# A change to a kernel

A Trainium2 kernel in Tile for eight cores. Each change is traced through the code before it is run; then its result is given, and at the end why.

## The reference

~~~python
import jax, jax.numpy as jnp
from jax import lax
import numpy as np
D_MODEL = 1024
BATCH = 1
SEQ = 2048
DEPTH = 1
D_MIX = D_MODEL
D_LRU = D_MIX // 2
LRU_HEADS = 8
LRU_HEAD_DIM = D_LRU // LRU_HEADS
LRU_CONV = 4
LRU_C = 8.0
D_POOL = D_MIX - D_LRU
POOL_WINDOWS = (2, 4, 8, 16)
POOL_GROUPS = len(POOL_WINDOWS)
POOL_GROUP_DIM = D_POOL // POOL_GROUPS
D_IN = 2 * D_LRU + D_POOL
D_FF = 3 * D_MODEL
FFN_CONV = 3
D_PLE = 256
EPS = 1e-6
kernel_name = 'hybrid_rglru_pool_block'
def rms_norm(x, g):
    xf = x.astype(jnp.float32)
    y = xf * lax.rsqrt(jnp.mean(xf * xf, axis=-1, keepdims=True) + EPS)
    return (y * g.astype(jnp.float32)).astype(x.dtype)
def causal_dwconv(x, w, b):
    k, c = w.shape
    y = lax.conv_general_dilated(x, w[:, None, :].astype(x.dtype), window_strides=(1,),
                                 padding=[(k - 1, 0)],
                                 dimension_numbers=('NWC', 'WIO', 'NWC'),
                                 feature_group_count=c)
    return y + b.astype(x.dtype)
def _lin_rec_combine(c1, c2):
    a1, b1 = c1
    a2, b2 = c2
    return a1 * a2, a2 * b1 + b2
def rg_lru(x, w_a, b_a, w_x, b_x, lam):
    bsz, s, _ = x.shape
    xf = x.astype(jnp.float32)
    xh = xf.reshape(bsz, s, LRU_HEADS, LRU_HEAD_DIM)
    r = jax.nn.sigmoid(jnp.einsum('bshi,hij->bshj', xh, w_a.astype(jnp.float32)).reshape(bsz, s, D_LRU) + b_a.astype(jnp.float32))
    i = jax.nn.sigmoid(jnp.einsum('bshi,hij->bshj', xh, w_x.astype(jnp.float32)).reshape(bsz, s, D_LRU) + b_x.astype(jnp.float32))
    log_a = -LRU_C * r * jax.nn.softplus(-lam.astype(jnp.float32))
    a = jnp.exp(log_a)
    mult = jnp.sqrt(-jnp.expm1(2.0 * log_a))
    _, h = lax.associative_scan(_lin_rec_combine, (a, mult * (i * xf)), axis=1)
    return h.astype(x.dtype)
def multiscale_pool(x, w_pool, b_pool, pool_scale):
    bsz, s, _ = x.shape
    xg = x.astype(jnp.float32).reshape(bsz, s, POOL_GROUPS, POOL_GROUP_DIM)
    cs = jnp.cumsum(xg, axis=1)
    count = jnp.arange(1, s + 1, dtype=jnp.float32)[None, :, None]
    outs = []
    for g, w in enumerate(POOL_WINDOWS):
        c = cs[:, :, g]
        lag = jnp.pad(c, ((0, 0), (w, 0), (0, 0)))[:, :s]
        mean = (c - lag) / jnp.minimum(count, float(w))
        outs.append(mean - xg[:, :, g])
    pooled = jnp.stack(outs, axis=2)
    y = jnp.einsum('bsgc,gcd->bsgd', pooled, w_pool.astype(jnp.float32)).reshape(bsz, s, D_POOL)
    y = (y + b_pool.astype(jnp.float32)) * pool_scale.astype(jnp.float32)
    return y.astype(x.dtype)
def setup_float32(seed: int = 0) -> dict:
    key = jax.random.key(0)
    ks = jax.random.split(key, 26)
    f32 = jnp.float32
    def nrm(k, shape, fan_in):
        return jax.random.normal(k, shape, f32) * (fan_in ** -0.5)
    def gain(k, shape):
        return 1.0 + 0.05 * jax.random.normal(k, shape, f32)
    def small(k, shape):
        return 0.02 * jax.random.normal(k, shape, f32)
    a_target = jax.random.uniform(ks[9], (DEPTH, D_LRU), f32, 0.9, 0.999)
    base = a_target ** (1.0 / LRU_C)
    lam = jnp.log(base) - jnp.log1p(-base)
    return {
        'x': jax.random.normal(ks[0], (BATCH, SEQ, D_MODEL), f32),
        'p': jax.random.normal(ks[1], (DEPTH, BATCH, SEQ, D_PLE), f32),
        'g_mix': gain(ks[2], (DEPTH, D_MODEL)),
        'w_in': nrm(ks[3], (DEPTH, D_MODEL, D_IN), D_MODEL),
        'w_conv_lru': nrm(ks[4], (DEPTH, LRU_CONV, D_LRU), LRU_CONV),
        'b_conv_lru': small(ks[5], (DEPTH, D_LRU)),
        'w_a': nrm(ks[6], (DEPTH, LRU_HEADS, LRU_HEAD_DIM, LRU_HEAD_DIM), LRU_HEAD_DIM),
        'b_a': small(ks[7], (DEPTH, D_LRU)),
        'w_x': nrm(ks[8], (DEPTH, LRU_HEADS, LRU_HEAD_DIM, LRU_HEAD_DIM), LRU_HEAD_DIM),
        'b_x': small(ks[10], (DEPTH, D_LRU)),
        'lam': lam,
        'w_pool': nrm(ks[11], (DEPTH, POOL_GROUPS, POOL_GROUP_DIM, POOL_GROUP_DIM), POOL_GROUP_DIM),
        'b_pool': small(ks[12], (DEPTH, D_POOL)),
        'pool_scale': gain(ks[13], (DEPTH, D_POOL)),
        'w_out': nrm(ks[14], (DEPTH, D_MIX, D_MODEL), D_MIX),
        'g_ffn': gain(ks[15], (DEPTH, D_MODEL)),
        'w_up': nrm(ks[16], (DEPTH, D_MODEL, 2 * D_FF), D_MODEL),
        'w_conv_ffn': nrm(ks[17], (DEPTH, FFN_CONV, 2 * D_FF), FFN_CONV),
        'b_conv_ffn': small(ks[18], (DEPTH, 2 * D_FF)),
        'w_down': nrm(ks[19], (DEPTH, D_FF, D_MODEL), D_FF),
        'g_ple': gain(ks[20], (DEPTH, D_MODEL)),
        'w_ple_gate': nrm(ks[21], (DEPTH, D_MODEL, D_MODEL), D_MODEL),
        'b_ple_gate': small(ks[22], (DEPTH, D_MODEL)),
        'w_ple_proj': nrm(ks[23], (DEPTH, D_PLE, D_MODEL), D_PLE),
        'g_final': gain(ks[24], (D_MODEL,)),
    }
def reference_float32(x, p, g_mix, w_in, w_conv_lru, b_conv_lru, w_a, b_a, w_x, b_x, lam,
              w_pool, b_pool, pool_scale, w_out, g_ffn, w_up, w_conv_ffn, b_conv_ffn,
              w_down, g_ple, w_ple_gate, b_ple_gate, w_ple_proj, g_final):
    h = x
    for i in range(DEPTH):
        u = rms_norm(h, g_mix[i])
        z = u @ w_in[i]
        z_lru = z[..., :D_LRU]
        z_gate = z[..., D_LRU:2 * D_LRU]
        z_pool = z[..., 2 * D_LRU:]
        xc = causal_dwconv(z_lru, w_conv_lru[i], b_conv_lru[i])
        y_lru = rg_lru(xc, w_a[i], b_a[i], w_x[i], b_x[i], lam[i]) * jax.nn.gelu(z_gate)
        y_pool = multiscale_pool(z_pool, w_pool[i], b_pool[i], pool_scale[i])
        h = h + jnp.concatenate([y_lru, y_pool], axis=-1) @ w_out[i]
        v = rms_norm(h, g_ffn[i])
        up = causal_dwconv(v @ w_up[i], w_conv_ffn[i], b_conv_ffn[i])
        gate = up[..., :D_FF]
        val = up[..., D_FF:]
        h = h + (jax.nn.gelu(gate) * val) @ w_down[i]
        q = rms_norm(h, g_ple[i])
        h = h + jax.nn.sigmoid(q @ w_ple_gate[i] + b_ple_gate[i]) * (p[i] @ w_ple_proj[i])
    return rms_norm(h, g_final)
_drawn_inputs = setup_float32
def setup_float32(seed=0):
    import zlib
    import numpy as np
    out = dict(_drawn_inputs(seed))
    spreads = {}
    factors = {'b_a': 36.713,
     'b_x': 28.019,
     'b_pool': 4.837,
     'b_conv_ffn': 4.577,
     'g_ple': 8.0,
     'b_ple_gate': 47.963}
    for name, (base, spread) in spreads.items():
        noise = np.random.default_rng([zlib.crc32(name.encode()), seed]).standard_normal(out[name].shape)
        drawn = base * np.exp(spread * noise) if base else spread * noise
        out[name] = __import__('jax').numpy.asarray(drawn.astype(out[name].dtype))
    for name, factor in factors.items():
        out[name] = (out[name] * factor).astype(out[name].dtype)
    return out
def setup_inputs():
    return {k: jnp.asarray(v).astype(jnp.bfloat16) for k, v in setup_float32(0).items()}
def reference(**inputs):
    out = reference_float32(**{k: v.astype(jnp.float32) for k, v in inputs.items()})
    return jax.tree.map(lambda v: v.astype(jnp.bfloat16), out)
~~~

## The kernel

This version passes the check below. Lines that stand in the diff are not repeated here, as marked.

~~~python
from contextlib import ExitStack
import numpy as np
from concourse import bass, mybir
from concourse.libnrt import (PhysicalAddress, get_dma_mask_from_physical,
                              logical_to_physical_core_id)
from concourse.masks import make_identity
AF = mybir.ActivationFunctionType
ALU = mybir.AluOpType
F32 = mybir.dt.float32
BF16 = mybir.dt.bfloat16
ET = mybir.EngineType
ALL = ("core_a", "core_b", "hbm")
P = 128
D = 1024
T = 256
HF = 2
J = T + HF
HX = 18
NX = T + HX
W = 512
KD = D // P
FF = 3072
NP = FF // P
EPS = 1e-6
GROUPS = [list(range(8))]
WINDOWS = (2, 4, 8, 16)
def input_shard_spec():
    return {"p": (None, None, ALL, None)}
def _core_tables():
    t = np.zeros((8, 64 + 64 + 80), np.float32)
    for c in range(8):
        t[c, 0] = 1.0 if c > 0 else 0.0
        m = np.array([1.0 if r < c else 0.0 for r in range(8)], np.float32)
        t[c, 8:40] = np.tile(m, 4)
        t[c, 40:72] = np.tile(1.0 - m, 4)
        for g, w in enumerate(WINDOWS):
            for j in range(HX):
                tok = c * T - HF + j
                t[c, 80 + g * HX + j] = w / min(max(tok, 0) + 1, w)
    return t
def kernel(tc, ins, outs):
    nc = tc.nc
    out = outs[0]
    x = ins["x"]
    act = nc.scalar.activation
    dve = nc.vector
    pool = nc.gpsimd
    mm = nc.tensor.matmul
    pid = nc.sync.partition_id()
    tab_np = _core_tables()
    NT = tab_np.shape[1]
    tab_d = nc.inline_tensor(tab_np, name="core_tab")
    with ExitStack() as es:
# ... lines 54 to 63 stand in the diff
            for h in range(parts):
                nc.sync.dma_start(
                    out=t[:, :, h * n:(h + 1) * n],
# ... lines 67 to 129 stand in the diff
        junk = mx.tile([P, D], BF16, name="junk")
        junk2 = mx.tile([P, D], BF16, name="junk2", tag="j2")
# ... lines 132 to 145 stand in the diff
            for h in range(2):
                k = 2 * kk + h
                sl = slice(k * P, (k + 1) * P)
                mm(pt_[:, h, HX:HX + P], xo[:, 0, sl], dgr[:, 0, :], start=True, stop=True,
# ... lines 150 to 205 stand in the diff
        zl = mx.tile([P, 4, NL], BF16, name="zl")
        xcb = mx.tile([P, 4, J], BF16, name="xcb")
        tg = mx.tile([P, 4, 2, J], F32, name="tg")
        vv = mx.tile([P, 4, J], F32, name="vv")
        vs = mx.tile([P, 4], F32, name="vs")
        av = mx.tile([P, 4, J], F32, name="av")
        a2 = mx.tile([P, 4, J], F32, name="a2")
        tt = mx.tile([P, 4, J], F32, name="tt", tag="tt")
        hh = mx.tile([P, 4, J], F32, name="hh")
        pp = mx.tile([P, 4, J], F32, name="pp")
        zp = mx.tile([P, 4, NZ], BF16, name="zp")
# ... lines 217 to 228 stand in the diff
                c = 2 * pr + h
                for k in range(4):
# ... lines 231 to 279 stand in the diff
            cc.remote_dma_broadcast_einops(
# ... lines 281 to 345 stand in the diff
        ch = mx.tile([P, 4, 8], F32, name="ch")
        co = mx.tile([P, 4, 8], F32, name="co")
        ev = every[:].rearrange("p r (c t) -> p t c r", t=2)
        flat = lambda t: t.rearrange("p c r -> p (c r)")
        mk = tab[:, 8:40].rearrange("p (c r) -> p c r", r=8)
        dve.tensor_tensor(ca[:], ev[:, 0], mk, ALU.mult)
        dve.tensor_tensor(ch[:], ev[:, 1], mk, ALU.mult)
        dve.tensor_tensor(flat(ca[:]), flat(ca[:]), tab[:, 40:72], ALU.add)
        dve.memset(ca[:, :, 0:1], 0.0)
        dve.tensor_tensor_scan(flat(co[:]), flat(ca[:]), flat(ch[:]), 0.0, ALU.mult, ALU.add)
# ... lines 356 to 361 stand in the diff
        sq = mx.tile([P, KD, J], BF16, name="sq", tag="dgc")
        hps = []
# ... lines 364 to 405 stand in the diff
        def fbias(i):
            return cf1[:, 48 + i:49 + i]
        mxs.close()
        fp = es.enter_context(tc.sbuf_pool(name="fp", bufs=1, reuse_waits="tile"))
        hF = fp.tile([P, NP, T], BF16, name="hF")
        w_up, w_down = ins["w_up"][0], ins["w_down"][0]
        bg_bc = cst.tile([P, D], BF16, name="bg_bc")
# ... lines 413 to 427 stand in the diff
                wg = wchunk(w_up, i // 4, "wg")
                wv_ = wchunk(w_up, 6 + i // 4, "wv")
                t = wd.tile([P, 4, D], BF16, name="wdn", tag="wdn")
# ... lines 431 to 441 stand in the diff
                t = fp.tile([P, T], F32, name="t", tag=f"t{half}", bufs=3)
                act(t[:], u[:, 2:2 + T], AF.Identity, scale=tap(2, ti), bias=fbias(ti))
                for k in (1, 0):
                    dve.scalar_tensor_tensor(t[:], u[:, k:k + T], tap(k, ti), t[:], ALU.mult, ALU.add)
                tl.append(t)
            act(tl[0][:], tl[0][:], AF.Gelu_apprx_tanh)
            dve.tensor_tensor(hF[:, i, :], tl[0][:], tl[1][:], ALU.mult)
# ... lines 449 to 454 stand in the diff
        nc.sync.dma_start(out=gf_bc[:], in_=ins["g_final"][None, :].partition_broadcast(P))
        for k in range(KD):
            for c in range(2):
                pool.tensor_scalar(wple[c][:, k, :], wple[c][:, k, :], cb_("g_ple", k), 1.0, ALU.mult, ALU.mult)
        for s_ in range(4):
            og.append(wp.tile([P, KD, W], BF16, name=f"og{s_}", tag="w"))
        st2 = fp.tile([P, 2, 16], F32, name="st2")
        ple = {}
        def norm_col(a, src, dst):
            lo, n = src
            t = st2[:, a, 14:15]
# ... lines 466 to 495 stand in the diff
            gp = ple[a, "gp"]
            nsub = D // width
            for j in range(nsub):
                lo = j * width
# ... lines 500 to 507 stand in the diff
                mm(h2, ident[:], lt[:, :width], start=False, stop=True, skip_group_check=True)
                act(jk[:, :width], h2, AF.Square, scale=1.0 / 32, accum_out=st2[:, a, 5 + j:6 + j])
# ... lines 510 to 519 stand in the diff
            s_ = 2 * a + n
            dst = og[s_]
            for arm in tc.SwitchCoreId([ET.Pool], n=128):
                r = arm.logical % 8
                phys = [logical_to_physical_core_id(arm.logical - r + q_, arm.node_id_4, trn_type="TRN2")
                        for q_ in range(8)]
                pa = PhysicalAddress.from_phys(phys[0], node_id=arm.node_id_4)
                cc.remote_dma(dst[:, r, :], fo[:], remote_sem=cc.sems[s_],
                              dma_engine_mask=get_dma_mask_from_physical(phys[r], phys[0]),
                              pid=pa.pnc, routing_id=pa.rid)
                if r == 0:
                    total = sum(get_dma_mask_from_physical(f, phys[0]).bit_count() for f in phys)
                    cc.wait_inc(cc.sems[s_], total, acquire=[dst[:]])
            view = out[0].rearrange("(r a p) f -> a p r f", r=8, a=2)[a][:, :, n * W:(n + 1) * W]
            with tc.If(pid == 0):
                nc.sync.dma_start(out=view, in_=dst[:])
        with tc.collective(replica_groups=GROUPS, shared_outs=[t[:] for t in og], sems=4) as cc:
            for i in range(NP - LAG, NP):
                for n in range(2):
                    down(0, i, n * W, W)
            for n in range(2):
                ple_part(0, n, n * W, W)
            norm_col(0, (0, 2), 4)
            for i in range(8):
                down(1, i, 0, W)
            ple_tr(0, 0, D)
            for i in range(8, NP):
                down(1, i, 0, W)
            ple_mm(0, range(KD))
            ple_part(1, 0, 0, W)
            for i in range(NP):
                down(1, i, W, 256)
            ple_out(0, W, cc)
            ple_tr(1, 0, W)
            ple_part(1, 1, W, 256)
            for i in range(12):
                down(1, i, W + 256, 256)
            ple_tr(1, W, 256)
            for i in range(12, NP):
                down(1, i, W + 256, 256)
            ple_part(1, 2, W + 256, 256)
            ple_mm(1, range(6))
            ple_tr(1, W + 256, 256)
            ple_mm(1, range(6, KD))
            norm_col(1, (0, 3), 4)
            ple_out(1, 256, cc)
~~~

## The check

Each version is built for the chip and then run in the instruction-level simulator with its race detector on. The run must end, and the outputs must be finite and agree with the reference within bounds. A version can fail by a data race, a semaphore race, a deadlock, NaN or inf, wrong values, a read of memory that it has not written, or a refusal by the build. The simulator fills memory that was never written with NaN and refuses most reads of bytes that still belong to an earlier tile. Tile gives a tile its slot at its first write; tiles of one tag take their slots in the order in which the code first writes them, while other ready work may be reordered; a deadlock over slots is found when the kernel is built.

## Change 1, to the kernel above

~~~diff
--- before.py
+++ after.py
@@ -54,10 +54,12 @@
         cst = es.enter_context(tc.sbuf_pool(name="cst", bufs=1))
         wp = es.enter_context(tc.sbuf_pool(name="wp", bufs=7))
         wd = es.enter_context(tc.sbuf_pool(name="wd", bufs=6))
-        ps = es.enter_context(tc.psum_pool(name="ps", bufs=4))
         es.enter_context(tc.manual_schedule(engines={ET.PE}))
+        front = ExitStack()
+        psa = front.enter_context(tc.psum_pool(name="psa", bufs=4))
+        front.enter_context(tc.manual_schedule(engines={ET.Activation, ET.DVE, ET.Pool}))
         def bank2(name, dt=F32):
-            return ps.tile([P, 2, W if dt == F32 else 2 * W], dt, name=name, tag="bk")
+            return psa.tile([P, 2, W if dt == F32 else 2 * W], dt, name=name, tag="bk2")
         def wchunk(src2d, c, name, parts=1):
             t = wp.tile([P, KD, W], BF16, name=name, tag="w")
             n = W // parts
@@ -67,63 +69,72 @@
                     in_=src2d[:, c * W + h * n:c * W + (h + 1) * n].rearrange("(k p) f -> p k f", p=P))
             return t
         xo = cst.tile([P, 2, D], BF16, name="xo")
-        xh = cst.tile([HX, D], BF16, name="xh")
+        xh = cst.tile([P, D], BF16, name="xh")
         tab = cst.tile([P, NT], F32, name="tab")
+        wab = cst.tile([P, 2, 4, P], BF16, name="wab")
+        stA = cst.tile([P, P], BF16, name="stA")
+        stB = cst.tile([P, P], BF16, name="stB")
+        warm = cst.tile([P, W], BF16, name="warm")
+        dve.memset(warm[:], 0.0)
+        dve.memset(stA[:], 0.0)
+        dve.memset(xh[:], 0.0)
+        dve.memset(wab[:], 0.0)
+        ident = cst.tile([P, P], BF16, name="ident")
+        make_identity(nc, ident[:])
         for a in range(2):
             nc.sync.dma_start(out=xo[:, a, :], in_=x[0, bass.ds(pid * T + a * P, P), :])
         hoff = (pid + 7) % 8 * T + (T - HX)
-        nc.sync.dma_start(out=xh[:], in_=x[0, bass.ds(hoff, HX), :])
+        nc.sync.dma_start(out=xh[:HX], in_=x[0, bass.ds(hoff, HX), :])
         w_in = ins["w_in"][0]
         w_lru = wchunk(w_in, 0, "w_lru", 2)
         nc.sync.dma_start(
             out=tab[:], in_=tab_d[bass.ds(pid, 1), :].partition_broadcast(P))
-        def rows_of(eng, names, nm):
-            aps = [(k, ins[k][0].rearrange("k c -> (k c)") if len(ins[k].shape) == 3 else ins[k][0])
-                   for k in names]
-            n = sum(ap.shape[0] for _, ap in aps) // P
-            t = cst.tile([n, P], BF16, name=nm)
+        def rows_of(eng, names, t):
             r, at = 0, {}
-            for k, ap in aps:
+            for k in names:
+                ap = ins[k][0]
+                ap = ap.rearrange("k c -> (k c)") if len(ap.shape) == 2 else ap
                 m = ap.shape[0] // P
                 eng.dma_start(out=t[r:r + m, :], in_=ap.rearrange("(r c) -> r c", c=P))
                 at[k] = r
                 r += m
-            return t, at, n
-        stA, atA, nA = rows_of(nc.scalar, ("g_mix", "w_conv_lru", "b_conv_lru", "b_a", "b_x", "lam"), "stA")
-        ident = cst.tile([P, P], BF16, name="ident")
-        make_identity(nc, ident[:])
-        wab = cst.tile([P, 2, 4, P], BF16, name="wab")
-        dve.memset(wab[:], 0.0)
+            return at, r
+        atA, nA = rows_of(nc.scalar, ("g_mix", "w_conv_lru", "b_conv_lru", "b_a", "b_x", "lam"), stA)
         for q, nm in enumerate(("w_a", "w_x")):
             wv = ins[nm][0].rearrange("(c two) i j -> two i c j", two=2)
             for h in range(2):
                 pool.dma_start(out=wab[h * 64:(h + 1) * 64, q, :, h * 64:(h + 1) * 64], in_=wv[h])
-        warm = cst.tile([P, W], BF16, name="warm")
-        dve.memset(warm[:], 0.0)
-        mean1 = cst.tile([P, P], BF16, name="mean1")
-        dve.memset(mean1[:], 1.0 / D)
-        mhalf = cst.tile([P, 1], F32, name="mhalf")
+        mhalf = cst.tile([P, 2], F32, name="mhalf")
         dve.memset(mhalf[:], -0.5)
         eps = cst.tile([P, 1], F32, name="eps")
         dve.memset(eps[:], EPS)
         dum = cst.tile([P, 1], F32, name="dum")
+        mean1 = cst.tile([P, P], BF16, name="mean1")
+        dve.memset(mean1[:], 1.0 / D)
         hid = cst.tile([P, P], BF16, name="hid")
         dve.tensor_scalar(hid[:], ident[:], 0.5, None, ALU.mult)
         wps = bank2("wps")
-        for i in range(10):
+        for i in range(17):
             mm(wps[:, 0, :], warm[:, :P], warm[:], start=True, stop=True)
         w_pl = wchunk(w_in, 2, "w_pl")
+        atB, nB = rows_of(nc.sync, ("b_pool", "pool_scale", "g_ffn", "g_ple"), stB)
+        wpool = cst.tile([P, 4, P], BF16, name="wpool")
+        nc.sync.dma_start(out=wpool[:], in_=ins["w_pool"][0].rearrange("g c d -> c g d"))
         w_gt = wchunk(w_in, 1, "w_gt")
-        w_out = [wchunk(ins["w_out"][0], c, f"w_out{c}") for c in range(2)]
+        w_out = [wchunk(ins["w_out"][0], c, f"w_out{c}") for c in (0, 1)]
+        stf = cst.tile([96, 2, P], BF16, name="stf")
+        wcf = ins["w_conv_ffn"][0].rearrange("k (r c) -> (k r) c", c=P)
+        nc.sync.dma_start(out=stf[0:96, 0, :], in_=wcf[0:96])
+        nc.sync.dma_start(out=stf[0:48, 1, :], in_=wcf[96:144])
+        nc.sync.dma_start(out=stf[48:96, 1, :], in_=ins["b_conv_ffn"][0].rearrange("(r c) -> r c", c=P))
+        ptok = cst.tile([P, 2, 256], BF16, name="ptok")
+        wproj = cst.tile([P, 2, D], BF16, name="wproj")
         def transpose_cols(src, n, name):
             pst = bank2("pst", BF16)
             nc.tensor.transpose(pst[:, 0, :n], src, ident[:n, :n])
             t = cst.tile([P, n], F32, name=name)
             dve.tensor_copy(t[:], pst[:, 0, :n])
             return t
-        colA = transpose_cols(stA[:], nA, "colA")
-        def ca_(nm, i=0, n=1):
-            return colA[:, atA[nm] + i:atA[nm] + i + n]
         mxs = ExitStack()
         mx = mxs.enter_context(tc.sbuf_pool(name="mx", bufs=1))
         stat = cst.tile([P, 8], F32, name="stat")
@@ -132,14 +143,20 @@
         act(junk[:], xo[:, 0, :], AF.Square, scale=1.0 / 32, accum_out=stat[:, 0:1])
         dve.scalar_tensor_tensor(junk2[:], xo[:, 1, :], 1.0 / D, xo[:, 1, :], ALU.mult, ALU.mult,
                                  accum_out=stat[:, 1:2])
-        act(junk[:HX], xh[:], AF.Square, scale=1.0 / 32, accum_out=stat[:HX, 2:3])
+        act(junk[:, :W], xh[:, :W], AF.Square, scale=1.0 / 32, accum_out=stat[:, 2:3])
+        dve.scalar_tensor_tensor(junk2[:, W:], xh[:, W:], 1.0 / D, xh[:, W:], ALU.mult, ALU.mult,
+                                 accum_out=stat[:, 3:4])
         dgr = mx.tile([P, 3, P], BF16, name="dgr")
-        for a in range(3):
-            n = HX if a == 2 else P
-            pool.tensor_scalar(stat[:n, 3 + a:4 + a], stat[:n, a:a + 1], EPS, 1.0, ALU.add, ALU.mult)
-            pool.tensor_tensor(stat[:n, 3 + a:4 + a], stat[:n, 3 + a:4 + a], mhalf[:n], ALU.pow)
-            dve.tensor_scalar(dgr[:n, a, :n], ident[:n, :n], stat[:n, 3 + a:4 + a],
-                              tab[:n, 0:1] if a == 2 else 1.0, ALU.mult, ALU.mult)
+        pool.tensor_scalar(stat[:, 4:6], stat[:, 0:2], EPS, 1.0, ALU.add, ALU.mult)
+        pool.tensor_tensor(stat[:, 4:6], stat[:, 4:6], mhalf[:], ALU.pow)
+        pool.tensor_scalar(stat[:, 6:7], stat[:, 2:3], stat[:, 3:4], EPS, ALU.add, ALU.add)
+        pool.tensor_tensor(stat[:, 6:7], stat[:, 6:7], mhalf[:, 0:1], ALU.pow)
+        colA = transpose_cols(stA[:], P, "colA")
+        def ca_(nm, i=0, n=1):
+            return colA[:, atA[nm] + i:atA[nm] + i + n]
+        for a in range(2):
+            dve.tensor_scalar(dgr[:, a, :], ident[:], stat[:, 4 + a:5 + a], None, ALU.mult)
+        dve.tensor_scalar(dgr[:, 2, :HX], ident[:, :HX], stat[:, 6:7], tab[:, 0:1], ALU.mult, ALU.mult)
         uT = mx.tile([P, KD, NX], BF16, name="uT", tag="uT")
         for kk in range(KD // 2):
             pt_ = bank2("ptr")
@@ -150,56 +167,44 @@
                    skip_group_check=True)
                 mm(pt_[:, h, HX + P:NX], xo[:, 1, sl], dgr[:, 1, :], start=False, stop=True,
                    skip_group_check=True)
-                mm(pt_[:, h, 0:HX], xh[:, sl], dgr[:HX, 2, :HX], start=False, stop=True,
+                mm(pt_[:, h, 0:HX], xh[:, sl], dgr[:, 2, :HX], start=False, stop=True,
                    skip_group_check=True)
-                if h:
-                    dve.tensor_scalar(uT[:, k, :], pt_[:, h, :NX], ca_("g_mix", k), None, ALU.mult)
-                else:
-                    act(uT[:, k, :], pt_[:, h, :NX], AF.Identity, scale=ca_("g_mix", k))
+            act(uT[:, 2 * kk, :], pt_[:, 0, :NX], AF.Identity, scale=ca_("g_mix", 2 * kk))
+            dve.tensor_scalar(uT[:, 2 * kk + 1, :], pt_[:, 1, :NX], ca_("g_mix", 2 * kk + 1), None, ALU.mult)
+        dgc = mx.tile([P, 4, 4, P], BF16, name="dgc", tag="dgc")
+        diag = [(lambda c=c, k=k: dve.tensor_scalar(
+            dgc[:, k, c, :], ident[:], ca_("w_conv_lru", 4 * k + c), 0.5, ALU.mult, ALU.mult))
+            for c in range(4) for k in range(4)]
         sm = cst.tile([P, 24, 4], F32, name="sm")
         lam = ca_("lam", 0, 4)
         neg, ab, e, d2, s, s2, q, sp, s4 = (sm[:, i, :] for i in range(9))
-        dve.tensor_scalar(neg, lam, -1.0, None, ALU.mult)
-        dve.tensor_tensor(ab, lam, neg, ALU.max)
-        act(e, ab, AF.Exp, scale=-1.0)
-        dve.tensor_scalar(d2, e, 2.0, None, ALU.add)
-        dve.reciprocal(d2, d2)
-        dve.tensor_tensor(s, e, d2, ALU.mult)
-        dve.tensor_tensor(s2, s, s, ALU.mult)
-        dve.tensor_scalar(q, s2, 1.0 / 13, None, ALU.mult)
-        for c in (11, 9, 7, 5, 3):
-            dve.scalar_tensor_tensor(q, q, 1.0 / c, s2, ALU.add, ALU.mult)
-        dve.scalar_tensor_tensor(q, q, 1.0, s, ALU.add, ALU.mult)
-        dve.tensor_scalar(sp, neg, 0.0, None, ALU.max)
-        dve.scalar_tensor_tensor(sp, q, 2.0, sp, ALU.mult, ALU.add)
-        dve.tensor_scalar(s4, sp, 4.0, None, ALU.mult)
-        dgc = mx.tile([P, 4, 4, P], BF16, name="dgc", tag="dgc")
-        for c in range(4):
-            for k in range(4):
-                pool.tensor_scalar(dgc[:, k, c, :], ident[:], ca_("w_conv_lru", 4 * k + c), 0.5,
-                                   ALU.mult, ALU.mult)
-        stB, atB, nB = rows_of(pool, ("g_ffn", "b_pool", "pool_scale", "g_ple"), "stB")
-        wpool = cst.tile([P, 4, P], BF16, name="wpool")
-        pool.dma_start(out=wpool[:], in_=ins["w_pool"][0].rearrange("g c d -> c g d"))
-        ptok = cst.tile([P, 2, 256], BF16, name="ptok")
-        pool.dma_start(out=ptok[:], in_=ins["p"][0, 0].rearrange("(a q) c -> q a c", q=P))
-        wproj = cst.tile([P, 2, D], BF16, name="wproj")
-        pool.dma_start(out=wproj[:], in_=ins["w_ple_proj"][0].rearrange("(k q) f -> q k f", q=P))
-        stf = cst.tile([96, 2, P], BF16, name="stf")
-        wcf = ins["w_conv_ffn"][0].rearrange("k (r c) -> (k r) c", c=P)
-        pool.dma_start(out=stf[0:96, 0, :], in_=wcf[0:96])
-        pool.dma_start(out=stf[0:48, 1, :], in_=wcf[96:144])
-        pool.dma_start(out=stf[48:96, 1, :], in_=ins["b_conv_ffn"][0].rearrange("(r c) -> r c", c=P))
+        soft = [lambda: dve.tensor_scalar(neg, lam, -1.0, None, ALU.mult),
+                lambda: dve.tensor_tensor(ab, lam, neg, ALU.max),
+                lambda: (act(e, ab, AF.Exp, scale=-1.0),
+                         dve.tensor_scalar(sp, neg, 0.0, None, ALU.max)),
+                lambda: None,
+                lambda: None,
+                lambda: dve.tensor_scalar(d2, e, 2.0, None, ALU.add),
+                lambda: dve.reciprocal(d2, d2),
+                lambda: dve.tensor_tensor(s, e, d2, ALU.mult),
+                lambda: dve.tensor_tensor(s2, s, s, ALU.mult),
+                lambda: dve.tensor_scalar(q, s2, 1.0 / 13, None, ALU.mult)]
+        for c_ in (11, 9, 7, 5, 3):
+            soft.append(lambda c_=c_: dve.scalar_tensor_tensor(q, q, 1.0 / c_, s2, ALU.add, ALU.mult))
+        soft += [lambda: dve.scalar_tensor_tensor(q, q, 1.0, s, ALU.add, ALU.mult),
+                 lambda: dve.scalar_tensor_tensor(sp, q, 2.0, sp, ALU.mult, ALU.add),
+                 lambda: dve.tensor_scalar(s4, sp, 4.0, None, ALU.mult)]
+        for i in range(max(len(diag), len(soft))):
+            if i < len(diag):
+                diag[i]()
+            if i < len(soft):
+                soft[i]()
         def bias_rows(dst, row):
-            mm(dst, stA[:], hid[:nA, row:row + 1].to_broadcast([nA, J]), start=False, stop=True)
-        def inproj2(w, pr, lo, name):
-            z = bank2(name)
-            for h in range(2):
-                c = 2 * pr + h
-                for k in range(KD):
-                    mm(z[:, h, :NX - lo], w[:, k, c * P:(c + 1) * P], uT[:, k, lo:],
-                       start=(k == 0), stop=(k == KD - 1))
-            return z
+            mm(dst, stA[:], hid[:, row:row + 1].to_broadcast([P, J]), start=False, stop=True)
+        def inproj(z, w, c, lo):
+            for k in range(KD):
+                mm(z[:, c % 2, :NX - lo], w[:, k, c * P:(c + 1) * P], uT[:, k, lo:],
+                   start=(k == 0), stop=(k == KD - 1))
         LZ = HX - HF - 3
         NL = NX - LZ
         NZ = NX - 1
@@ -217,12 +222,9 @@
         yT = mx.tile([P, KD, J], BF16, name="yT")
         mine = mx.tile([P, 4, 2], F32, name="mine")
         every = mx.tile([P, 8, 8], F32, name="every")
-        def lru_in(pr):
-            z = inproj2(w_lru, pr, LZ, "zl")
-            if pr:
-                dve.tensor_copy(zl[:, 2:4, :], z[:, :, :NL])
-            else:
-                act(zl[:, 0:2, :], z[:, :, :NL], AF.Identity)
+        zero = mx.tile([P, J], F32, name="zero")
+        wpa = cst.tile([P, 3, 4, P], BF16, name="wpa")
+        pool.memset(zero[:], 0.0)
         def lru_conv(pr):
             xc = bank2("xc")
             for h in range(2):
@@ -231,49 +233,84 @@
                     mm(xc[:, h, :J], dgc[:, k, c, :], zl[:, c, k:k + J], start=(k == 0), stop=False)
                 bias_rows(xc[:, h, :J], atA["b_conv_lru"] + c)
             act(xcb[:, 2 * pr:2 * pr + 2, :], xc[:, :, :J], AF.Identity)
-        def lru_gate(c):
+        def gate_mm(c):
             g = bank2("g")
-            for q, nm in enumerate(("b_a", "b_x")):
-                mm(g[:, q, :J], wab[:, q, c, :], xcb[:, c, :], start=True, stop=False)
-                bias_rows(g[:, q, :J], atA[nm] + c)
+            for q_, nm in enumerate(("b_a", "b_x")):
+                mm(g[:, q_, :J], wab[:, q_, c, :], xcb[:, c, :], start=True, stop=False)
+                bias_rows(g[:, q_, :J], atA[nm] + c)
+            return g
+        def gate_act(c, g):
             act(tg[:, c, :, :], g[:, :, :J], AF.Tanh)
             dve.scalar_tensor_tensor(vv[:, c, :], tg[:, c, 0, :], 1.0, s4[:, c:c + 1].to_broadcast([P, J]),
                                      ALU.add, ALU.mult, accum_out=vs[:, c:c + 1])
-        def lru_decay(pr):
+        def pr_(t, pr):
+            return t[:, 2 * pr:2 * pr + 2, :]
+        def gx(pr):
+            return tg[:, 2 * pr:2 * pr + 2, 1, :]
+        def pool_in(pr):
+            z = bank2("zp")
+            inproj(z, w_pl, 2 * pr, 1)
+            inproj(z, w_pl, 2 * pr + 1, 1)
+            return z
+        l1 = mx.tile([P, 4, NZ], BF16, name="l1", tag="l1")
+        l2 = mx.tile([P, 3, NZ], BF16, name="l2", tag="l2")
+        def pool_sums(pr):
             sl = slice(2 * pr, 2 * pr + 2)
-            act(tt[:, sl, :], vv[:, sl, :], AF.Tanh)
-            act(a2[:, sl, :], vv[:, sl, :], AF.Exp, scale=-2.0)
-            act(av[:, sl, :], vv[:, sl, :], AF.Exp, scale=-1.0)
-            gx = tg[:, sl, 1, :]
-            dve.scalar_tensor_tensor(gx, gx, 1.0, xcb[:, sl, :], ALU.add, ALU.mult)
-            dve.scalar_tensor_tensor(a2[:, sl, :], a2[:, sl, :], 1.0, tt[:, sl, :], ALU.add, ALU.mult)
-        def lru_scan(pr):
-            sl = slice(2 * pr, 2 * pr + 2)
-            gx = tg[:, sl, 1, :]
-            act(a2[:, sl, :], a2[:, sl, :], AF.Sqrt)
-            dve.tensor_tensor(gx, a2[:, sl, :], gx, ALU.mult)
-            dve.tensor_scalar(tg[:, sl, 1, 0:HF], tg[:, sl, 1, 0:HF], tab[:, 0:1], None, ALU.mult)
+            pool.tensor_tensor(l1[:, sl, 1:], zp[:, sl, 1:], zp[:, sl, :NZ - 1], ALU.add)
+            lo = max(2 * pr, 1)
+            pool.tensor_tensor(l2[:, lo - 1:2 * pr + 1, 3:], l1[:, lo:2 * pr + 2, 3:],
+                               l1[:, lo:2 * pr + 2, 1:NZ - 2], ALU.add)
+        z0 = bank2("zl")
+        inproj(z0, w_lru, 0, LZ)
+        inproj(z0, w_lru, 1, LZ)
+        act(pr_(zl, 0), z0[:, :, :NL], AF.Identity)
+        z1 = bank2("zl")
+        inproj(z1, w_lru, 2, LZ)
+        lru_conv(0)
+        inproj(z1, w_lru, 3, LZ)
+        dve.tensor_copy(pr_(zl, 1), z1[:, :, :NL])
+        g0 = gate_mm(0)
+        g1 = gate_mm(1)
+        gate_act(0, g0)
+        gate_act(1, g1)
+        lru_conv(1)
+        act(pr_(tt, 0), pr_(vv, 0), AF.Tanh)
+        zq0 = pool_in(0)
+        act(pr_(a2, 0), pr_(vv, 0), AF.Exp, scale=-2.0)
+        dve.scalar_tensor_tensor(gx(0), gx(0), 1.0, pr_(xcb, 0), ALU.add, ALU.mult)
+        g2 = gate_mm(2)
+        g3 = gate_mm(3)
+        gate_act(2, g2)
+        gate_act(3, g3)
+        dve.scalar_tensor_tensor(pr_(a2, 0), pr_(a2, 0), 1.0, pr_(tt, 0), ALU.add, ALU.mult)
+        dve.tensor_copy(pr_(zp, 0), zq0[:, :, :NZ])
+        act(pr_(tt, 1), pr_(vv, 1), AF.Tanh)
+        act(pr_(a2, 1), pr_(vv, 1), AF.Exp, scale=-2.0)
+        dve.scalar_tensor_tensor(gx(1), gx(1), 1.0, pr_(xcb, 1), ALU.add, ALU.mult)
+        dve.scalar_tensor_tensor(pr_(a2, 1), pr_(a2, 1), 1.0, pr_(tt, 1), ALU.add, ALU.mult)
+        dve.tensor_tensor(vs[:], vs[:], vv[:, :, T], ALU.subtract)
+        dve.tensor_tensor(vs[:], vs[:], vv[:, :, T + 1], ALU.subtract)
+        for g, w in enumerate(WINDOWS):
+            pool.tensor_scalar(wpa[:, 0, g, :], wpool[:, g, :], 1.0 / w, 1.0, ALU.mult, ALU.mult)
+            pool.tensor_scalar(wpa[:, 1, g, :], wpool[:, g, :], -1.0, 1.0, ALU.mult, ALU.mult)
+        pool_sums(0)
+        act(pr_(av, 0), pr_(vv, 0), AF.Exp, scale=-1.0)
+        act(pr_(av, 1), pr_(vv, 1), AF.Exp, scale=-1.0)
+        act(mine[:, :, 0], vs[:], AF.Exp, scale=-1.0)
+        zq1 = pool_in(1)
+        act(pr_(a2, 0), pr_(a2, 0), AF.Sqrt)
+        act(pr_(a2, 1), pr_(a2, 1), AF.Sqrt)
+        dve.tensor_copy(pr_(zp, 1), zq1[:, :, :NZ])
+        def p_scan(c):
+            dve.tensor_tensor_scan(pp[:, c, :], av[:, c, :], zero[:], 1.0, ALU.mult, ALU.add)
+        for pr in range(2):
+            if pr == 0:
+                p_scan(0)
+            dve.tensor_tensor(gx(pr), pr_(a2, pr), gx(pr), ALU.mult)
+            dve.tensor_scalar(gx(pr)[:, :, 0:HF], gx(pr)[:, :, 0:HF], tab[:, 0:1], None, ALU.mult)
             for c in (2 * pr, 2 * pr + 1):
                 dve.tensor_tensor_scan(hh[:, c, :], av[:, c, :], tg[:, c, 1, :], 0.0, ALU.mult, ALU.add)
-        def pool_in(pr):
-            z = inproj2(w_pl, pr, 1, "zp")
-            act(zp[:, 2 * pr:2 * pr + 2, :], z[:, :, :NZ], AF.Identity)
-        lru_in(0)
-        lru_in(1)
-        lru_conv(0)
-        pool_in(0)
-        lru_conv(1)
-        lru_gate(0)
-        lru_gate(1)
-        lru_gate(2)
-        lru_gate(3)
-        lru_decay(0)
-        lru_decay(1)
-        dve.tensor_tensor(vs[:], vs[:], vv[:, :, T], ALU.subtract)
-        dve.tensor_tensor(vs[:], vs[:], vv[:, :, T + 1], ALU.subtract)
-        act(mine[:, :, 0], vs[:], AF.Exp, scale=-1.0)
-        lru_scan(0)
-        lru_scan(1)
+        pool_sums(1)
         dve.tensor_copy(mine[:, :, 1], hh[:, :, T - 1])
         with tc.collective(replica_groups=GROUPS, shared_outs=[every[:]], sems=1) as cc:
             (recv,) = cc.sems
@@ -281,65 +318,52 @@
                 every[:], mine[:].rearrange("p a b -> p (a b)"), remote_sem=recv,
                 repeat="R p f -> S p R f")
             cc.wait_inc(recv, 16, acquire=[every[:]])
-        pool_in(1)
-        wpa = cst.tile([P, 2, 4, P], BF16, name="wpa")
-        for g, w in enumerate(WINDOWS):
-            pool.tensor_scalar(wpa[:, 0, g, :], wpool[:, g, :], 1.0 / w, 1.0, ALU.mult, ALU.mult)
-            pool.tensor_scalar(wpa[:, 1, g, :], wpool[:, g, :], -1.0, 1.0, ALU.mult, ALU.mult)
-        colB = transpose_cols(stB[:], nB, "colB")
+        zg = []
+        for pr in range(2):
+            z = bank2("zg")
+            inproj(z, w_gt, 2 * pr, HX - HF)
+            inproj(z, w_gt, 2 * pr + 1, HX - HF)
+            zg.append(z)
+        colB = transpose_cols(stB[:], P, "colB")
+        cf0 = transpose_cols(stf[:, 0, :], 96, "cf0")
+        cf1 = transpose_cols(stf[:, 1, :], 96, "cf1")
         def cb_(nm, i=0, n=1):
             return colB[:, atB[nm] + i:atB[nm] + i + n]
         bps = sm[:, 12, :]
         dve.tensor_tensor(bps, cb_("b_pool", 0, 4), cb_("pool_scale", 0, 4), ALU.mult)
+        p_scan(1)
+        gg = mx.tile([P, 4, J], F32, name="gg", tag="tt")
+        for pr in range(2):
+            act(pr_(gg, pr), zg[pr][:, :, :J], AF.Gelu_apprx_tanh)
         NS = NZ - J + HX
-        lv = mx.tile([P, 4, 4, NS], F32, name="lv", tag="j2")
+        o = NZ - J
+        l3 = mx.tile([P, 2, NS], F32, name="l3")
+        l4 = mx.tile([P, NS], F32, name="l4")
         sbc = mx.tile([P, 4, HX], BF16, name="sbc")
-        cur = zp
-        for g, w in enumerate(WINDOWS):
-            h = w // 2
-            src = zp[:, g:, :] if g == 0 else lv[:, g - 1, g:, :]
-            pool.tensor_tensor(lv[:, g, g:, w - 1:NS], src[:, :, w - 1:NS], src[:, :, w - 1 - h:NS - h], ALU.add)
-            pool.tensor_tensor(sbc[:, g, :], lv[:, g, g, NS - HX:NS],
-                               tab[:, 80 + g * HX:80 + (g + 1) * HX], ALU.mult)
-        o = NZ - J
+        pool.tensor_tensor(l3[:, :, 7:], l2[:, 1:3, 7:NS], l2[:, 1:3, 3:NS - 4], ALU.add)
+        pool.tensor_tensor(l4[:, 15:], l3[:, 1, 15:], l3[:, 1, 7:NS - 8], ALU.add)
+        for g, src in enumerate((l1[:, 0], l2[:, 0], l3[:, 0], l4)):
+            pool.tensor_tensor(sbc[:, g, :], src[:, o:NS], tab[:, 80 + g * HX:80 + (g + 1) * HX], ALU.mult)
         for pr in range(2):
             yp = bank2("yp")
             for h in range(2):
                 g = 2 * pr + h
-                w = WINDOWS[g]
+                src = l1[:, 0] if g == 0 else l2[:, g - 1]
                 mm(yp[:, h, :J], wpa[:, 1, g, :], zp[:, g, o:], start=True, stop=False,
                    skip_group_check=True)
-                for sft in range(w):
-                    mm(yp[:, h, HX:J], wpa[:, 0, g, :], zp[:, g, o + HX - sft:NZ - sft], start=False,
-                       stop=(sft == w - 1), skip_group_check=True)
+                for sft in range(0, WINDOWS[g], 4):
+                    mm(yp[:, h, HX:J], wpa[:, 0, g, :], src[:, o + HX - sft:NZ - sft], start=False,
+                       stop=False, skip_group_check=True)
                 mm(yp[:, h, 0:HX], wpa[:, 0, g, :], sbc[:, g, :], start=False, stop=True,
                    skip_group_check=True)
+            for h in range(2):
+                g = 2 * pr + h
                 act(yT[:, 4 + g, :], yp[:, h, :J], AF.Identity, scale=cb_("pool_scale", g),
                     bias=bps[:, g:g + 1])
-        pT = mx.tile([P, 2, T], BF16, name="pT")
-        ptb = bank2("ptb", BF16)
-        for k in range(2):
-            for a in range(2):
-                nc.tensor.transpose(ptb[:, 0, k * T + a * P:k * T + (a + 1) * P],
-                                    ptok[:, a, k * P:(k + 1) * P], ident[:])
-        dve.tensor_copy(pT[:].rearrange("p k t -> p (k t)"), ptb[:, 0, :2 * T])
-        proj = cst.tile([P, 2, D], BF16, name="proj")
-        for a in range(2):
-            pj = bank2("pj")
-            for n in range(2):
-                for k in range(2):
-                    mm(pj[:, n, :], pT[:, k, a * P:(a + 1) * P], wproj[:, k, n * W:(n + 1) * W],
-                       start=(k == 0), stop=(k == 1))
-            act(proj[:, a, :].rearrange("p (n f) -> p n f", n=2), pj[:], AF.Identity, scale=0.5)
-        gg = mx.tile([P, 4, J], F32, name="gg", tag="tt")
-        for pr in range(2):
-            z = inproj2(w_gt, pr, HX - HF, "zg")
-            act(gg[:, 2 * pr:2 * pr + 2, :], z[:, :, :J], AF.Gelu_apprx_tanh)
         act(dum[:], gg[:, 3, J - 1:J], AF.Sqrt, scale=0.0)
-        zero = mx.tile([P, J], F32, name="zero")
-        pool.memset(zero[:], 0.0)
         for c in range(4):
-            dve.tensor_tensor_scan(pp[:, c, :], av[:, c, :], zero[:], 1.0, ALU.mult, ALU.add)
+            if c > 1:
+                p_scan(c)
             dve.tensor_tensor(pp[:, c, :], pp[:, c, :], gg[:, c, :], ALU.mult)
             pool.tensor_tensor(hh[:, c, :], hh[:, c, :], gg[:, c, :], ALU.mult)
         ca = mx.tile([P, 4, 8], F32, name="ca")
@@ -356,6 +380,12 @@
         for c in range(4):
             dve.scalar_tensor_tensor(yT[:, c, :], pp[:, c, :], co[:, c, 7:8], hh[:, c, :],
                                      ALU.mult, ALU.add)
+        front.close()
+        ps = es.enter_context(tc.psum_pool(name="ps", bufs=8, reuse_waits="tile"))
+        def bank(name, dt=F32):
+            return ps.tile([P, W if dt == F32 else 2 * W], dt, name=name, tag="bk")
+        mid = ExitStack()
+        mid.enter_context(tc.manual_schedule(engines={ET.Activation, ET.DVE, ET.Pool}))
         hT = cst.tile([P, KD, J], BF16, name="hT")
         vT = cst.tile([P, KD, J], BF16, name="vT")
         hg = mx.tile([P, KD, J], BF16, name="hg", tag="uT")
@@ -364,42 +394,43 @@
         def wo(d, k):
             return w_out[d // 4][:, k, (d % 4) * P:(d % 4 + 1) * P]
         for d in range(KD):
-            if d % 2 == 0:
-                hps.append(bank2("hp"))
-            hp = hps[d // 2][:, d % 2, :]
+            hp = bank("hp")
+            hps.append(hp)
             sl = slice(d * P, (d + 1) * P)
             for k in range(4):
                 mm(hp[:, :J], wo(d, 4 + k), yT[:, 4 + k, :], start=(k == 0), stop=False,
                    skip_group_check=True)
-            mm(hp[:, 0:HF], xh[:, sl], ident[:HX, HX - HF:HX], start=False, stop=False,
+            mm(hp[:, 0:HF], xh[:, sl], ident[:, HX - HF:HX], start=False, stop=False,
                skip_group_check=True)
             for a in range(2):
                 mm(hp[:, HF + a * P:HF + (a + 1) * P], xo[:, a, sl], ident[:], start=False, stop=False,
                    skip_group_check=True)
         for k in range(2):
             for d in range(KD):
-                mm(hps[d // 2][:, d % 2, :J], wo(d, k), yT[:, k, :], start=False, stop=False,
-                   skip_group_check=True)
+                mm(hps[d][:, :J], wo(d, k), yT[:, k, :], start=False, stop=False, skip_group_check=True)
         for d in range(KD):
-            hp = hps[d // 2][:, d % 2, :]
+            hp = hps[d]
             for k in range(2, 4):
                 mm(hp[:, :J], wo(d, k), yT[:, k, :], start=False, stop=(k == 3), skip_group_check=True)
             act(sq[:, d, :], hp[:, :J], AF.Square)
-            dve.tensor_copy(hT[:, d, :], hp[:, :J])
+            if d in (1, 3, 5):
+                act(hT[:, d, :], hp[:, :J], AF.Identity)
+            else:
+                dve.tensor_copy(hT[:, d, :], hp[:, :J])
+        for d in (0, 2, 1, 4, 3, 6, 5, 7):
             dve.tensor_scalar(hg[:, d, :], hT[:, d, :], cb_("g_ffn", d), None, ALU.mult)
-        ss = bank2("ss")
+        ss = bank("ss")
         for d in range(KD):
-            mm(ss[:, 0, :J], mean1[:], sq[:, d, :], start=(d == 0), stop=(d == KD - 1))
+            mm(ss[:, :J], mean1[:], sq[:, d, :], start=(d == 0), stop=(d == KD - 1))
+        rf = mx.tile([P, J], F32, name="rf")
         rs = mx.tile([P, J], BF16, name="rs")
-        rf = mx.tile([P, J], F32, name="rf")
-        act(rf[:], ss[:, 0, :J], AF.Sqrt, bias=eps[:])
+        act(rf[:], ss[:, :J], AF.Sqrt, bias=eps[:])
         with nc.allow_low_precision(reason="scale of bf16 activations"):
             dve.reciprocal(rs[:], rf[:])
         dve.tensor_scalar(rs[:, 0:HF], rs[:, 0:HF], tab[:, 0:1], None, ALU.mult)
         for d in range(KD):
             dve.tensor_tensor(vT[:, d, :], hg[:, d, :], rs[:], ALU.mult)
-        cf0 = transpose_cols(stf[:, 0, :], 96, "cf0")
-        cf1 = transpose_cols(stf[:, 1, :], 96, "cf1")
+        mid.close()
         def tap(k, i):
             r = k * 48 + i
             return (cf0 if r < 96 else cf1)[:, r % 96:r % 96 + 1]
@@ -413,15 +444,32 @@
         gf_bc = cst.tile([P, D], BF16, name="gf_bc")
         acc = {}
         for a in range(2):
-            acc[a] = bank2("acc")
+            acc[a] = [bank("acc"), bank("acc")]
             for d in range(KD):
-                mm(acc[a][:, d // 4, (d % 4) * P:(d % 4 + 1) * P],
+                mm(acc[a][d // 4][:, (d % 4) * P:(d % 4 + 1) * P],
                    hT[:, d, HF + a * P:HF + (a + 1) * P], ident[:],
                    start=(d % 4 == 0), stop=False, skip_group_check=True)
         def down(a, i, lo, n):
-            mm(acc[a][:, lo // W, lo % W:lo % W + n], hF[:, i, a * P:(a + 1) * P],
+            mm(acc[a][lo // W][:, lo % W:lo % W + n], hF[:, i, a * P:(a + 1) * P],
                wdn[i // 4][:, i % 4, lo:lo + n], start=False, stop=(i == NP - 1), skip_group_check=True)
         wdn, wple, og = [], [], []
+        pT = fp.tile([P, 2, T], BF16, name="pT")
+        proj = cst.tile([P, 2, D], BF16, name="proj")
+        def proj_part(j):
+            if j == 0:
+                ptb = bank("ptb", BF16)
+                for k in range(2):
+                    for a in range(2):
+                        nc.tensor.transpose(ptb[:, k * T + a * P:k * T + (a + 1) * P],
+                                            ptok[:, a, k * P:(k + 1) * P], ident[:])
+                dve.tensor_copy(pT[:].rearrange("p k t -> p (k t)"), ptb[:, :2 * T])
+                return
+            a, n = (j - 1) // 2, (j - 1) % 2
+            pj = bank("pj")
+            for k in range(2):
+                mm(pj[:], pT[:, k, a * P:(a + 1) * P], wproj[:, k, n * W:(n + 1) * W],
+                   start=(k == 0), stop=(k == 1))
+            act(proj[:, a, n * W:(n + 1) * W], pj[:], AF.Identity, scale=0.5)
         LAG = 2
         for i in range(NP):
             if i % 4 == 0:
@@ -431,11 +479,13 @@
                 nc.sync.dma_start(out=t[:], in_=w_down[i * P:(i + 4) * P, :].rearrange(
                     "(k p) f -> p k f", p=P))
                 wdn.append(t)
+                if i == 0:
+                    nc.sync.dma_start(out=ptok[:], in_=ins["p"][0, 0].rearrange("(a q) c -> q a c", q=P))
+                    nc.sync.dma_start(out=wproj[:], in_=ins["w_ple_proj"][0].rearrange("(k q) f -> q k f", q=P))
             cs = slice((i % 4) * P, (i % 4 + 1) * P)
             tl = []
-            u2 = bank2("u")
             for half, w in enumerate((wg, wv_)):
-                u = u2[:, half, :]
+                u = bank("u")
                 for k in range(KD):
                     mm(u[:, :J], w[:, k, cs], vT[:, k, :], start=(k == 0), stop=(k == KD - 1))
                 ti = half * NP + i
@@ -449,6 +499,8 @@
             if i >= LAG:
                 for n in range(2):
                     down(0, i - LAG, n * W, W)
+            if i >= 8 and i % 3 == 2 and (i - 8) // 3 < 5:
+                proj_part((i - 8) // 3)
         for c in range(2):
             wple.append(wchunk(ins["w_ple_gate"][0], c, f"wple{c}"))
         nc.sync.dma_start(out=bg_bc[:], in_=ins["b_ple_gate"][0:1, :].partition_broadcast(P))
@@ -466,30 +518,30 @@
             dve.tensor_scalar(t, st2[:, a, lo:lo + 1], st2[:, a, lo + 1:lo + 2], EPS, ALU.add, ALU.add)
             for j in range(2, n):
                 dve.tensor_tensor(t, t, st2[:, a, lo + j:lo + j + 1], ALU.add)
-            pool.tensor_tensor(st2[:, a, dst:dst + 1], t, mhalf[:], ALU.pow)
+            pool.tensor_tensor(st2[:, a, dst:dst + 1], t, mhalf[:, 0:1], ALU.pow)
         def ple_part(a, j, lo, n):
             if a not in ple:
                 hb = fp.tile([P, D], BF16, name="hb", tag="hb", bufs=2)
                 jk = fp.tile([P, W], BF16, name="jk", tag="jk", bufs=2)
                 qT = fp.tile([P, D], BF16, name="qT", tag="qT", bufs=2)
-                ple[a] = hb, jk, qT, bank2("qps", BF16)
+                ple[a] = hb, jk, qT, bank("qps", BF16)
             hb, jk, qT, qps = ple[a]
-            src = acc[a][:, lo // W, lo % W:lo % W + n]
+            src = acc[a][lo // W][:, lo % W:lo % W + n]
             dve.tensor_copy(hb[:, lo:lo + n], src)
             act(jk[:, :n], src, AF.Square, scale=1.0 / 32, accum_out=st2[:, a, j:j + 1])
         def ple_tr(a, lo, n):
             hb, jk, qT, qps = ple[a]
             for k in range(lo // P, (lo + n) // P):
-                nc.tensor.transpose(qps[:, 0, k * P:(k + 1) * P], hb[:, k * P:(k + 1) * P], ident[:])
-            dve.tensor_copy(qT[:, lo:lo + n], qps[:, 0, lo:lo + n])
+                nc.tensor.transpose(qps[:, k * P:(k + 1) * P], hb[:, k * P:(k + 1) * P], ident[:])
+            dve.tensor_copy(qT[:, lo:lo + n], qps[:, lo:lo + n])
         def ple_mm(a, ks):
             hb, jk, qT, qps = ple[a]
             if 0 in ks:
-                ple[a, "gp"] = bank2("gp")
+                ple[a, "gp"] = [bank("gp"), bank("gp")]
             gp = ple[a, "gp"]
             for n in range(2):
                 for k in ks:
-                    mm(gp[:, n, :], qT[:, k * P:(k + 1) * P], wple[n][:, k, :],
+                    mm(gp[n][:], qT[:, k * P:(k + 1) * P], wple[n][:, k, :],
                        start=(k == 0), stop=(k == KD - 1))
         def ple_out(a, width, cc):
             hb, jk, qT, qps = ple[a]
@@ -500,8 +552,8 @@
                 ns = slice(lo, lo + width)
                 lg = fp.tile([P, W], F32, name="lg", tag="lg", bufs=2)
                 lt = fp.tile([P, W], BF16, name="lt", tag="lt", bufs=2)
-                h2 = acc[a][:, lo // W, lo % W:lo % W + width]
-                dve.scalar_tensor_tensor(lg[:, :width], gp[:, lo // W, lo % W:lo % W + width],
+                h2 = acc[a][lo // W][:, lo % W:lo % W + width]
+                dve.scalar_tensor_tensor(lg[:, :width], gp[lo // W][:, lo % W:lo % W + width],
                                          st2[:, a, 4:5], bg_bc[:, ns], ALU.mult, ALU.add)
                 act(lt[:, :width], lg[:, :width], AF.Tanh, scale=0.5)
                 dve.scalar_tensor_tensor(lt[:, :width], lt[:, :width], 1.0, proj[:, a, ns], ALU.add, ALU.mult)
@@ -510,10 +562,10 @@
             norm_col(a, (5, nsub), 10)
             r = st2[:, a, 10:11]
             fo = [fp.tile([P, W], BF16, name="fo", tag="fo", bufs=4) for _ in range(2)]
-            dve.scalar_tensor_tensor(fo[0][:], acc[a][:, 0, :], r, gf_bc[:, :W], ALU.mult, ALU.mult)
+            dve.scalar_tensor_tensor(fo[0][:], acc[a][0][:], r, gf_bc[:, :W], ALU.mult, ALU.mult)
             gather(a, 0, fo[0], cc)
             fs = fp.tile([P, W], BF16, name="fs", tag="fs", bufs=1)
-            act(fs[:], acc[a][:, 1, :], AF.Identity, scale=r)
+            act(fs[:], acc[a][1][:], AF.Identity, scale=r)
             dve.tensor_tensor(fo[1][:], fs[:], gf_bc[:, W:], ALU.mult)
             gather(a, 1, fo[1], cc)
         def gather(a, n, fo, cc):
~~~

### Trace

1. Hunks in order.
   - Pools: `ps` (4 slots) becomes `psa`, tag "bk2", two banks per slot. A manual order for Activation, DVE and Pool is opened in `front`.
   - `xh`, `stA` and `stB` become 128-row tiles in `cst`, with early memsets. `rows_of` now fills a given tile. `mhalf` is [P,2], and the loads of `wpool`, `stf` and the `stB` rows move to `nc.sync`.
   - Norm: `stat` columns are reassigned, and `dgr` and `xh` are used over all 128 rows. `colA` is now a 128-row transpose.
   - The softplus and `dgc` instructions are interleaved through lists.
   - LRU and pool phases are reordered. `lv` is replaced by `l1` to `l4`, and `wpa` gains an unused third plane.
   - After the collective come `zg`, `colB`, `cf0` and `cf1`, then pool sums and scans.
   - `front.close()` is followed by `ps` with 8 one-bank slots, tag "bk". `hps` holds eight tiles, and the `mid` manual order covers the out projection.
   - Later, `acc` and `gp` become lists of banks, `proj_part` runs inside the FFN loop, and `ptok` and `wproj` load there.

2. PSUM slots in `front`. A slot is [P,2,512] F32 = 4 KiB, so four slots fill 16 KiB. Do the live tiles ever exceed four in code order? First trips: `wps`, `pst`, then four `ptr`, each read by its `act` and `dve.tensor_scalar` before the next. Middle: `z0` is read, then `z1` and `xc` are live (2). `g0` and `g1` follow after `dve.tensor_copy(pr_(zl, 1), z1...)`. Then `zq0`, `g2` and `g3` are live (3), and `zq0` is copied before `zq1`. Last: `zg[0]`, `zg[1]` and one transpose (3), then `yp`. The maximum is three, and PE, Activation, DVE and Pool keep code order, so no slot cycle arises.

3. Row staging. For `stA` the rows are `g_mix` 8, `w_conv_lru` 16, `b_conv_lru` 4, `b_a` 4, `b_x` 4, `lam` 4: 40 of 128. `dve.memset(stA[:], 0.0)` writes rows 40 to 127 as well, so the full transpose for `colA` and the full contraction in `bias_rows` read written bytes. `hid[:, row:row+1]` has 128 rows, and the zero rows add nothing.

4. `xh` has `dve.memset(xh[:], 0.0)` and then a DMA into `xh[:HX]`. Rows 18 to 127 are zero, so `stat` rows there become EPS to the power -0.5, which is finite. In `dgr[:, 2, :HX]`, `ident[:, :HX]` is zero on those rows. The product is finite and closes.

5. Who writes `stB` before its first read? It is declared as `stB = cst.tile([P, P], BF16, name="stB")`. The memsets beside it name `warm`, `stA`, `xh` and `wab`, not `stB`. The only other writer is `rows_of(nc.sync, ("b_pool", "pool_scale", "g_ffn", "g_ple"), stB)`. Trips: `b_pool` 512/128 = 4 rows, r = 0 to 3; `pool_scale` 4 rows, to 7; `g_ffn` 8 rows, to 15; `g_ple` 8 rows, to 23. `nB` is 24. Rows 24 to 127 have no writer.

6. Does the read stay within 24 rows? Earlier it was `transpose_cols(stB[:], nB, "colB")` on a 24-row tile. Now it is `colB = transpose_cols(stB[:], P, "colB")`, hence `nc.tensor.transpose(pst[:, 0, :128], stB[:], ident[:128, :128])`. The stationary and moving operands cover 128 partitions, so 104 unwritten rows × 128 elements × 2 B per row are read. No omitted range hides a memset: `stB` was created in a shown line of the old code and its new declaration is new text in the diff.

7. What do those bytes hold? `cst` is the first SBUF pool, with bufs=1 and a name per tile, so no earlier tile owned them; they hold the fill of NaN. The Trainium skill describes the PE transpose as a matmul against identity, `out = in.T @ identity`. Taken as arithmetic, each output column sums NaN × 0 over rows 24 to 127, so even the useful columns 0 to 23 become NaN. If the transpose only moves data, columns 24 to 127 of `pst` are NaN and `dve.tensor_copy(t[:], pst[:, 0, :n])` reads them. Either way the unwritten read happens on every schedule.

8. Remaining places. `cf0` and `cf1`: `stf[0:96, 0]`, `stf[0:48, 1]` and `stf[48:96, 1]` cover the 96 rows, so these transposes are whole.

9. Pool sums: NZ = 273, J = 258, o = 15, NS = 33. `l1` is written from 1. `l2[...,3:]` reads `l1` from 3 and from 1. `l3` from 7 reads `l2` from 7 and 3; `l4` from 15 reads `l3` from 15 and 7. `sbc` reads 15 to 32, 18 columns. For g = 3, sft = 0, 4, 8, 12 on `l2[:, 2]` gives starts 33, 29, 25, 21, all written; four 4-windows make 16. For g = 2, sft = 0, 4 makes 8. For g = 0 and g = 1 one trip of `l1` or `l2` gives 2 and 4. The values are right.

10. Tag "tt": `gg` takes the slot after `pr_(tt, 1)` is last read by the DVE in the `a2` product, which precedes it in code. It closes.

11. Later PSUM: eight `hp` tiles fill 8 banks. `ss` needs a slot, and all reads of `hps` stand before it. In the FFN, `acc` holds 4 banks, leaving 4 for `u`, `ptb` and `pj`. In the tail, `acc` 4 + `qps` 1 + `gp` 2 = 7, `qps` of a = 1 makes 8, and `gp` of a = 1 follows `ple_out(0, ...)`. No cycle shows. Each `acc` bank gets one `start=True`, at d = 0 and d = 4.

12. `proj_part` trips are i = 8, 11, 14, 17, 20 for j = 0 to 4. `ptok` and `wproj` load at i = 0 and `proj` is first read in `ple_out`, so all five parts exist by then.

13. Weighing. Steps 2 and 8 to 12 close. Steps 5 to 7 do not: the transpose for `colB` certainly reads 104 rows of `stB` that no instruction writes. The read comes first and the NaN follows from it, through `bps` or `colB` itself. The forecast is a failure as a read of never-written memory, with NaN as its close alternative label.

Verdict before the run: it reads memory that it has not written, or goes out of bounds (chance of passing: 4 in 100).

### Result

The version produced NaN or inf.

~~~text
concourse.bass_interp.WorkerFailure: Worker process crashed during simulation: 1 (exit code 1), 2 (exit code 1), 3 (exit code 1), 4 (exit code 1), 5 (exit code 1), 6 (exit code 1), 7 (exit code 1), 8 (exit code 1)
Worker 1 raised bass_rust.NonfiniteError: pst_505 has 13312 nan elements, 81.25%
(The other workers' errors are in this exception's `raised`, and on stderr.)
~~~

## Trying a fix

Steps 5 to 7 found it: `nB` is 24, so 104 rows of `stB` stay unwritten. The `colB` transpose moves them into 104 of 128 columns of `pst`: 104 × 128 = 13312 elements, 81.25%. A zero fill like `stA`'s supplies those rows.

~~~diff
--- before.py
+++ after.py
@@ -78,4 +78,5 @@
         dve.memset(warm[:], 0.0)
         dve.memset(stA[:], 0.0)
+        dve.memset(stB[:], 0.0)
         dve.memset(xh[:], 0.0)
         dve.memset(wab[:], 0.0)
~~~

The fill writes all 128 rows before the four loads overwrite rows 0 to 23, and Tile orders the loads behind it, so `colB` becomes finite. It adds no tile and no space. The other padded operands, `xh`, `stA` and `wab`, have fills, and `stf` is read over 96 loaded rows. The NaN stopped the run in the middle, so a race or wrong value in the later PSUM, pool or gather code could still be hidden. Chance of passing: 87 in 100.

The patched version passed the check.

The pass confirms that clearing `stB` removes the NaN and that nothing hidden behind it fails the check; the patched version was not run on a chip. The patch removes the unwritten read and keeps the 128-row transpose that the change introduced. The rows that it fills reach only columns 24 to 127 of `colB`, which nothing uses, so in the simulator it changes no value that the kernel uses: it satisfies the check. It adds one DVE memset, behind which the four `stB` loads must wait. No other printed tile needs the same repair.

## Why change 1 failed

The rule comes from the code and the check's description: a transpose covers whichever rows it is given, and the simulator fills memory never written with NaN. So every row inside the transpose's range whose output column is read afterwards, as the copy out of `pst` here reads all 128, needs a writer, whether or not the kernel uses the copied column.

In the earlier kernel `rows_of` made the tile `[n, P]` and the call passed `nB`, so tile and read both ended at the last loaded row.

The NaN did not reach a value that the kernel uses: the count in the message is that of the 104 unused columns alone, and `cb_` reads none of them after the copy into `colB`. What the same transpose does with leftover bytes on a chip was not tested.

The trace in hindsight. The forecast of a failure from the unwritten rows of `stB` was right; its first label, a refused read of unwritten memory, was not, and the alternative in step 13, NaN, is what was reported. Steps 5 and 6 decided it, and both hold.

Step 13 is false in "the NaN follows from it, through `bps` or `colB` itself": the message puts the NaN in `pst`, before either, and `bps` uses only columns 0 to 7, which are finite.

Step 1 is false where it gives `xh`, `stA` and `stB` "early memsets": the diff clears `xh` and `stA` but not `stB`, as step 5 then finds.

Step 7 left two cases open. The result settles them: "even the useful columns 0 to 23 become NaN" did not happen, since all 16384 elements would then be NaN; the transpose moved data.

The patched version passed with the code of steps 2 to 4 and 8 to 12 unchanged, in line with what they concluded.

To carry over. When a staging tile grows from its loaded rows to all 128 partitions and its transpose grows with it, count the rows the loads fill, tile by tile, and check that something writes the rest or that the transpose stops at the last loaded row: here `stA` had a memset and `stB` had neither.
